# A change to a kernel

A Trainium2 kernel in raw Bass. Each change is traced through the code before it is run; then its result is given, and at the end why.

## The inputs

From the reference program:

~~~python
D_MODEL = 1024
BATCH = 1
SEQ = 256
DEPTH = 1
DEC_BATCH = 1
DEC_SEQ = 64
PAST_LEN = 512
CHUNK = 64
HEAD_DIM = 64
MIX_DIM = D_MODEL
ATT_DIM = MIX_DIM // 2
N_HEADS = ATT_DIM // HEAD_DIM
N_KV_HEADS = max(1, N_HEADS // 4)
Q_PER_KV = N_HEADS // N_KV_HEADS
KV_DIM = N_KV_HEADS * HEAD_DIM
CONV_DIM = MIX_DIM - ATT_DIM
CONV_W = 3
WINDOW = 128
WIN_CHUNKS = WINDOW // CHUNK
IN_DIM = ATT_DIM + 2 * KV_DIM + 3 * CONV_DIM
SPLITS = (ATT_DIM, ATT_DIM + KV_DIM, ATT_DIM + 2 * KV_DIM,
          ATT_DIM + 2 * KV_DIM + CONV_DIM, ATT_DIM + 2 * KV_DIM + 2 * CONV_DIM)
N_EXPERTS = 32
TOP_K = 4
D_FF = D_MODEL
SWIGLU_LIMIT = 7.0
SWIGLU_ALPHA = 1.702
ROW_BLOCK = 128
EPS = 1e-6
NEG = -1e30
kernel_name = 'hybrid_swa_sink_shortconv_moe_stream_step'
_drawn_inputs = setup_inputs
def setup_inputs(seed: int = 0) -> dict:
    key = jax.random.key(seed)
    ks = jax.random.split(key, 19)
    win_cache = min(WINDOW, PAST_LEN)
    def nrm(k, shape, scale=1.0):
        return jax.random.normal(k, shape, jnp.float32) * scale
    return {
        'x_prompt': nrm(ks[0], (BATCH, SEQ, D_MODEL)),
        'x_sample': nrm(ks[1], (DEC_BATCH, DEC_SEQ, D_MODEL)),
        'cache_k': nrm(ks[2], (DEPTH, DEC_BATCH, win_cache, N_KV_HEADS, HEAD_DIM)),
        'cache_v': nrm(ks[3], (DEPTH, DEC_BATCH, win_cache, N_KV_HEADS, HEAD_DIM)),
        'state_conv': nrm(ks[4], (DEPTH, DEC_BATCH, CONV_W - 1, CONV_DIM)),
        'norm1_g': 1.0 + nrm(ks[5], (DEPTH, D_MODEL), 0.1),
        'w_in': nrm(ks[6], (DEPTH, D_MODEL, IN_DIM), D_MODEL ** -0.5),
        'q_norm_g': 1.0 + nrm(ks[7], (DEPTH, HEAD_DIM), 0.1),
        'k_norm_g': 1.0 + nrm(ks[8], (DEPTH, HEAD_DIM), 0.1),
        'sinks': nrm(ks[9], (DEPTH, N_HEADS), 1.0),
        'conv_w': nrm(ks[10], (DEPTH, CONV_W, CONV_DIM), CONV_W ** -0.5),
        'w_out': nrm(ks[11], (DEPTH, MIX_DIM, D_MODEL), MIX_DIM ** -0.5),
        'norm2_g': 1.0 + nrm(ks[12], (DEPTH, D_MODEL), 0.1),
        'w_router': nrm(ks[13], (DEPTH, D_MODEL, N_EXPERTS), D_MODEL ** -0.5),
        'b_router': nrm(ks[14], (DEPTH, N_EXPERTS), 0.01),
        'w_gu': nrm(ks[15], (DEPTH, N_EXPERTS, D_MODEL, 2 * D_FF), D_MODEL ** -0.5),
        'b_gu': nrm(ks[16], (DEPTH, N_EXPERTS, 2 * D_FF), 0.01),
        'w_down': nrm(ks[17], (DEPTH, N_EXPERTS, D_FF, D_MODEL), D_FF ** -0.5),
        'b_down': nrm(ks[18], (DEPTH, N_EXPERTS, D_MODEL), 0.01),
    }
def setup_inputs(seed=0):
    import zlib
    import numpy as np
    out = dict(_drawn_inputs(seed))
    spreads = {}
    factors = {'q_norm_g': 2.719, 'sinks': 8.0, 'b_gu': 8.0, 'b_down': 8.0}
    for name, (base, spread) in spreads.items():
        noise = np.random.default_rng([zlib.crc32(name.encode()), seed]).standard_normal(out[name].shape)
        drawn = base * np.exp(spread * noise) if base else spread * noise
        out[name] = __import__('jax').numpy.asarray(drawn.astype(out[name].dtype))
    for name, factor in factors.items():
        out[name] = (out[name] * factor).astype(out[name].dtype)
    return out
~~~

## The kernel

This version passes the check below. Parts that the changes do not touch are left out, as marked.

~~~python
from contextlib import ExitStack
import concourse.bass as bass
from concourse import mybir
ALU = mybir.AluOpType
ACT = mybir.ActivationFunctionType
AX = mybir.AxisListType
F32 = mybir.dt.float32
F32R = mybir.dt.float32r
I32 = mybir.dt.int32
P = 128
CHUNK = 64
HEAD_DIM = 64
TOP_K = 4
# ... lines 14 to 16 left out
CAP = 64
NO_LOGIT = 3.0e38
def hybrid_layer_kernel(nc, x_prompt, x_sample, cache_k, cache_v, state_conv, norm1_g, w_in, q_norm_g,
# ... lines 20 to 22 left out
    SEQ, D = x_prompt.shape[1:]
    DEC = x_sample.shape[1]
# ... lines 25 to 27 left out
    KV = NKV * HEAD_DIM
    ATT = NH * HEAD_DIM
    CONV = conv_w.shape[2]
    CW = conv_w.shape[1]
    WIN = cache_k.shape[2]
    NE = w_router.shape[2]
    FF = w_down.shape[2]
    KT = D // P
    FT = FF // P
    CT = CONV // P
    TOK = SEQ + DEC
    NT = 3
    TT = [(0, P), (P, P), (2 * P, DEC)]
    HALF = D // 2
    QT = ATT // P
    NCH = TOK // CHUNK
    SAMPLE = NCH - 1
    MIX = (ATT + CONV) // P
# ... lines 46 to 49 left out
    GUC, DNC = KT, FT * D // FLAT
    CH = GUC + DNC
    FPC = FLAT // D
# ... lines 53 to 57 left out
    with ctx:
        def sb(name, shape, dt=F32):
            return ctx.enter_context(nc.sbuf_tensor(name, shape, dt))
        class Region:
# ... lines 62 to 66 left out
            def put(self, name, *shape, dt=F32, at=None, rows=P):
                size = 4
                for d in shape:
                    size *= d
                at = self.at if at is None else at
                assert at % 32 == 0 and at + size <= self.size, (self.name, name, at + size)
                self.at = at + -(-size // 32) * 32
                return nc.alloc_sbuf_tensor_at(name, [rows, *shape], dt, offset=self.base + at)
        def sem(name):
            return ctx.enter_context(nc.semaphore(name))
# ... lines 77 to 83 stand in the diff
        ring = ring_region.put("ring", RING, FLAT)
        FREE_SLOTS = 2
        w_qkv = ring_region.put("w_qkv", KT, QKV, at=FREE_SLOTS * SLOT)
        QKV_SLOTS = ring_region.at // SLOT
        w_chc = ring_region.put("w_chc", KT, 2 * CONV)
        w_b = ring_region.put("w_b", KT, CONV)
        BCH_SLOTS = ring_region.at // SLOT
        w_o = ring_region.put("w_o", MIX, D)
        mixT = ring_region.put("mixT", MIX, TOK)
        uT = ring_region.put("uT", CT, UW)
        bias_rows = ring_region.put("bias_rows", 2 * FF, rows=NE, at=15 * SLOT)
        work_region = Region("work_region", 39936)
# ... lines 96 to 101 left out
        oh = work_region.put("oh", NT, 2, CAP)
# ... lines 103 to 109 left out
        v_nat = work_region.put("v_nat", NT, KV, at=0)
        k_out = work_region.put("k_out", 2, KV)
        ck_nat = work_region.put("ck_nat", KV)
        cv_nat = work_region.put("cv_nat", KV)
        vec_rows = work_region.put("vec_rows", P, rows=NV)
# ... lines 115 to 128 stand in the diff
        before = sb("before", [P, P])
        head_ones = sb("head_ones", [P, P])
# ... lines 131 to 136 stand in the diff
        b_guT = sb("b_guT", [P, 2 * FT, NE])
        x = sb("x", [P, NT, D])
        hn = sb("hn", [P, NT, D])
        ckT = sb("ckT", [P, P])
# ... lines 141 to 143 left out
        u_out = probsT[0:CW - 1, :, :]
        smx = sb("smx", [P, 8, 4])
        st = sb("st", [P, 4, NT])
        lg = sb("lg", [P, NT, NE])
        top8 = sb("top8", [P, NT, 8])
        top4 = sb("top4", [P, NT, 8])
        left = sb("left", [P, NT, NE])
        sel = sb("sel", [P, NT, NE])
        neg_top = sb("neg_top", [P, NT])
        gates = sb("gates", [P, NT, NE])
        gsum = sb("gsum", [P, NT])
        rank = sb("rank", [P, NT, NE])
        counts = sb("counts", [P, NE], I32)
        most = sb("most", [P, 1])
        most_i = sb("most_i", [P, 1], I32)
# ... lines 159 to 161 left out
        first_marked = sem("first_marked")
        b_down_in, sink_in, router_in = sem("b_down_in"), sem("sink_in"), sem("router_in")
        vec_in, bias_in, ck_in, cv_in = (sem(n) for n in ("vec_in", "bias_in", "ck_in", "cv_in"))
        chunk_in = [sem(f"chunk_in{q}") for q in range(RING)]
        chunk_used = sem("chunk_used")
        kv_stored = sem("kv_stored")
        y_stored = sem("y_stored")
        zeroed, consts, eps_set, heads_set = sem("zeroed"), sem("consts"), sem("eps_set"), sem("heads_set")
        router_set, conv_pad = sem("router_set"), sem("conv_pad")
        x_sumsq, x_std, x_rstd, x_scaled = (sem(n) for n in ("x_sumsq", "x_std", "x_rstd", "x_scaled"))
        vec_turned, vec_ready = sem("vec_turned"), sem("vec_ready")
        bias_turned, bias_ready = sem("bias_turned"), sem("bias_ready")
        x_turned, xnT_ready = sem("x_turned"), sem("xnT_ready")
# ... lines 175 to 180 stand in the diff
            "sink_set", "scores_done", "smx_step", "smx_neg", "exp_done", "probs_ready"))
        probs_turned, probsT_ready, att_done, att_mixed = (sem(n) for n in (
            "probs_turned", "probsT_ready", "att_done", "att_mixed"))
        k_turned, k_out_ready, u_turned, u_out_ready = (sem(n) for n in (
# ... lines 185 to 191 stand in the diff
        rows_moved, round_set = sem("rows_moved"), sem("round_set")
        gates_turned, gatesT_ready = sem("gates_turned"), sem("gatesT_ready")
        oh_ready, ohg_step, ohg_ready, oh_turned, gate_ready, ohT_ready = (sem(n) for n in (
            "oh_ready", "ohg_step", "ohg_ready", "oh_turned", "gate_ready", "ohT_ready"))
        gathered, xT_front, xT_back = sem("gathered"), sem("xT_front"), sem("xT_back")
        hn_padded = sem("hn_padded")
        g_copied, u_copied, gu_turned = sem("g_copied"), sem("u_copied"), sem("gu_turned")
        g_biased, g_ready, u_biased, u_clipped, sig_ready, gs_ready, he_ready = (sem(n) for n in (
            "g_biased", "g_ready", "u_biased", "u_clipped", "sig_ready", "gs_ready", "he_ready"))
        yh_ready, yl_ready = sem("yh_ready"), sem("yl_ready")
        scattered, last_but_one, added, y_ready = (sem(n) for n in ("scattered", "last_but_one", "added", "y_ready"))
# ... lines 203 to 206 left out
        SS_BANK = [6, 7]
        BCH_BANK = [3, 4, 5]
        SC = ps[:, 6:8, :].rearrange("p a (b k) -> p (a b) k", b=2)
# ... lines 210 to 219 stand in the diff
                return ps[:, 0:2, :].rearrange("p a (k t) -> p (a k) t", t=n)
            return ps[:, 3, :].rearrange("p (k t) -> p k t", t=n)
        def gu_banks(j):
            return ps[:, 0:4, :] if j == 0 else ps[:, 4:8, :]
# ... lines 224 to 230 stand in the diff
        GT = ps[0:NE, 7, 0:NT * P]
        Y_LAST = ps[:, 4:6, :]
        LAST_BANK = [2, 3, 0, 1, 6, 7]
# ... lines 234 to 242 left out
        NTH = {ec: n for n, ec in enumerate(ORDER)}
# ... lines 244 to 251 left out
        def key_window(c):
            if c == SAMPLE:
                return 0, WIN + DEC
            first = max(0, c - WIN // CHUNK)
            return (first % 2) * CHUNK, (c + 1 - first) * CHUNK
        def features(part, f):
            m, a = f // FPC, f % FPC
            first = part * FF + m * FPC * P + a
# ... lines 260 to 281 left out
        def _(sp):
            def load(e, c, slot, arrived):
                src = gu_dram[e, c] if c < GUC else dn_dram[e, c - GUC]
# ... lines 285 to 288 left out
            sp.wait_ge(bias_in, 16)
            sp.wait_ge(sink_in, 16)
            sp.dma_start(w_chc[:, :, :], in_dram[:, :, QKV + CONV:IN_DIM]).then_inc(wch_in, 16)
            sp.dma_start(w_b[:, :, :], in_dram[:, :, QKV:QKV + CONV]).then_inc(wb_in, 16)
# ... lines 293 to 296 left out
            sp.dma_start(w_o[:, QT:MIX, :],
                         w_out[0, ATT:ATT + CONV, :].rearrange("(j p) n -> p j n", p=P)).then_inc(wo_in, 16)
            for n, (e, c) in enumerate(ORDER):
                if n == FREE_SLOTS:
# ... lines 301 to 308 stand in the diff
            def store_y(told, base, times):
                for t, (_, n) in enumerate(TT):
                    sp.wait_ge(told, base + 2 * (t + 1))
                    dst = y_prompt[0, t * P:(t + 1) * P, :] if t < 2 else y_sample[0]
                    sp.dma_start(dst, x[0:n, t, :]).then_inc(y_stored, 16)
                sp.wait_ge(y_stored, 16 * NT * times)
            store_y(added, 2 * NT * (PAIRS - 2), 1)
            def again(n, e):
                sp.wait_ge(chunk_used, n * CH + ALL - CH)
# ... lines 318 to 324 stand in the diff
            pool.memset(ones[:, :], 1.0).then_inc(zeroed, 1)
            pool.wait_ge(zeroed, 2)
            pool.affine_select(out=ident[:, :], in_=ident[:, :], compare_op=ALU.not_equal, fill=1.0,
# ... lines 328 to 334 stand in the diff
            pool.memset(hn[DEC:P, NT - 1, :], 0.0).then_inc(hn_padded, 1)
            roll = WIN - DEC
            rows_of = lambda a: a[0, 0].rearrange("t h d -> t (h d)")
            pool.wait_ge(ck_in, 16)
            pool.dma_start(rows_of(new_k_sample)[0:roll, :], ck_nat[DEC:WIN, :]).then_inc(kv_stored, 16)
            pool.wait_ge(cv_in, 16)
            pool.dma_start(rows_of(new_v_sample)[0:roll, :], cv_nat[DEC:WIN, :]).then_inc(kv_stored, 16)
            pool.wait_ge(v_ready, 2)
            pool.dma_start(rows_of(new_v_prompt), v_nat[:, 1, :]).then_inc(kv_stored, 16)
            pool.dma_start(rows_of(new_v_sample)[roll:WIN, :], v_nat[0:DEC, 2, :]).then_inc(kv_stored, 16)
            pool.wait_ge(k_out_ready, 2)
            pool.dma_start(rows_of(new_k_prompt), k_out[:, 0, :]).then_inc(kv_stored, 16)
            pool.dma_start(rows_of(new_k_sample)[roll:WIN, :], k_out[0:DEC, 1, :]).then_inc(kv_stored, 16)
            pool.wait_ge(bch_done, 3 * CT)
# ... lines 349 to 359 stand in the diff
            pe.wait_ge(consts, 3)
            for t, (_, n) in enumerate(TT):
                pe.wait_ge(x_scaled, t + 1)
                per = KT // len(XT_BANK[t])
                for k in range(KT):
                    out = ps[:, XT_BANK[t][k // per], (k % per) * n:(k % per + 1) * n]
# ... lines 366 to 372 stand in the diff
            def turn_biases():
                pe.wait_ge(bias_in, 16)
                for f in range(2 * FT):
                    last = nc.tensor.transpose(ps[:, 6, f * NE:(f + 1) * NE], bias_rows[:, features(f // FT, f % FT)],
                                               ident[0:NE, 0:NE])
                last.then_inc(bias_turned, 1)
            pe.wait_ge(xnT_ready, len(TT) + 2)
# ... lines 380 to 390 left out
            for i in range(1 + QT):
                if i == 2:
                    pe.wait_ge(vec_ready, 2)
                for k in range(KT):
                    cols = w_qkv[:, k, ATT:ATT + KV] if i == 0 else w_qkv[:, k, (i - 1) * P:i * P]
# ... lines 396 to 442 left out
            def attend(c):
# ... lines 444 to 450 left out
                for b in range(4):
                    g, jp = b // 2, b % 2
                    cols = slice(g * HEAD_DIM, (g + 1) * HEAD_DIM)
# ... lines 454 to 465 left out
            for n in range(3 * CT):
# ... lines 467 to 485 left out
                if n % 2 == 0:
                    if n // 2 >= 1:
                        turn_probs(n // 2 - 1)
                    if n // 2 < NCH:
                        scores(n // 2)
                elif n >= 3:
# ... lines 492 to 538 stand in the diff
                    for t in tiles:
                        last = mm(out[:, k, 0:experts * CAP], hn[:, t, k * P:(k + 1) * P],
# ... lines 541 to 566 stand in the diff
                    last = nc.tensor.transpose(GT[:, t * P:(t + 1) * P], gates[:, t, :], ident[:, :])
                last.then_inc(gates_turned, 1)
            def gate_up(j, k):
                first, second = NTH[(2 * j, k)], NTH[(2 * j + 1, k)]
                for n in (first, second):
                    pe.wait_ge(chunk_in[n % RING], arrivals(n))
                for n in range(FLAT // 512):
                    cols = slice(n * 512, (n + 1) * 512)
# ... lines 575 to 580 left out
            def down(j, m, hid=he, out=Y):
                first, second = NTH[(2 * j, GUC + m)], NTH[(2 * j + 1, GUC + m)]
                for n in (first, second):
                    pe.wait_ge(chunk_in[n % RING], arrivals(n))
                for a in range(FPC):
                    for half in range(2):
                        f = FPC * m + a
                        cols = slice(a * D + half * HALF, a * D + (half + 1) * HALF)
# ... lines 589 to 607 left out
            def scatter(j, u):
                t, half = u // 2, u % 2
                cols = slice(half * HALF, (half + 1) * HALF)
                for y in (y_hi, y_lo):
                    last = mm(ps[:, half, :], ohT[:, t * P:(t + 1) * P], y[:, cols],
                              start=(y is y_hi), stop=(y is y_lo and j != BIASED), skip_group_check=True)
                if j == BIASED:
                    last = mm(ps[:, half, :], gatesT[:, t * P:(t + 1) * P], b_dn[:, cols], start=False, stop=True,
                              skip_group_check=True)
# ... lines 617 to 627 stand in the diff
                        if j == 1:
                            turn_gu(1, gu_banks(0))
                    if k in (1, 3, 5) and j >= 2:
                        if k == 1:
                            pe.wait_ge(ohT_ready, j - 1)
                            pe.wait_ge(yl_ready, j - 1)
                            if j - 2 == BIASED:
                                pe.wait_ge(gatesT_ready, 1)
# ... lines 636 to 725 left out
        def _(act):
            A = nc.scalar.activation
            rows = vec_rows
            act.dma_start(rows[V_G1:V_G1 + KT, :], norm1_g.rearrange("l (k p) -> (l k) p", p=P)).then_inc(vec_in, 16)
            act.dma_start(rows[V_CONV:V_CONV + CW * CT, :],
                           conv_w.rearrange("l w (c p) -> (l w c) p", p=P)).then_inc(vec_in, 16)
            for g in range(2):
# ... lines 733 to 740 stand in the diff
            act.wait_ge(eps_set, 1)
            for t, (_, n) in enumerate(TT):
# ... lines 743 to 745 left out
                A(junk[0:n, :], x[0:n, t, :], ACT.Square, accum_out=st[0:n, 0, t:t + 1]).then_inc(x_sumsq, 1)
# ... lines 747 to 749 left out
            def square_head(i):
                act.wait_ge(qk_done, i + 1)
                A(qk_sq[:, i, :], ps[:, QK_BANK[i], 0:TOK], ACT.Square).then_inc(qk_squared, 1)
# ... lines 753 to 784 left out
            for n in range(3 * CT):
                if n % 3 == 0:
                    act.wait_ge(bch_done, n + 1)
                    if n:
                        act.wait_ge(u_ready, n // 3)
                    nc.scalar.copy(c_sb[:, :], ps[:, BCH_BANK[0], 0:TOK]).then_inc(c_copied, 1)
                if n % 2 == 0:
                    if n // 2 >= 1:
                        copy_probsT(n // 2 - 1)
                    if n // 2 < NCH:
                        exps(n // 2)
                elif n == 1:
# ... lines 797 to 829 stand in the diff
            def copy_g(banks):
                nc.scalar.copy(gu_sb[:, 0:FF], banks[:, 0:2, :].rearrange("p a n -> p (a n)")).then_inc(g_copied, 1)
            def sigmoid(told, j):
                act.wait_ge(g_ready, told)
                A(xT[j % 2][:, :, :], ge[:, :, :], ACT.Sigmoid, scale=ALPHA).then_inc(sig_ready, 1)
            def scale_y(told, rows):
# ... lines 836 to 846 stand in the diff
                    act.wait_ge(chunk_used, used_up_to(2 * j - 3, CH - 1))
                    act.wait_ge(scattered, 2 * NT * (j - 2))
# ... lines 849 to 874 left out
        def _(dve):
# ... lines 876 to 878 left out
            V.memset(head_ones[:, :], 0.0).then_inc(heads_set, 1)
            dve.wait_ge(heads_set, 1)
# ... lines 881 to 887 stand in the diff
                dve.wait_ge(x_std, t + 1)
                V.reciprocal(st[0:n, 2, t:t + 1], st[0:n, 1, t:t + 1]).then_inc(x_rstd, 1)
                dve.wait_ge(x_rstd, t + 1)
                V.tensor_scalar(hn[0:n, t, :], x[0:n, t, :], st[0:n, 2, t:t + 1], None, ALU.mult
                                ).then_inc(x_scaled, 1)
            dve.wait_ge(vec_turned, 2)
            V.tensor_copy(vec[:, :], ps[:, B_VEC, 0:NV]).then_inc(vec_ready, 1)
            V.tensor_copy(ckT[:, :], ps[:, B_VEC, P:2 * P]).then_inc(vec_ready, 1)
            dve.wait_ge(vec_ready, 1)
            for t, (t0, n) in enumerate(TT):
                dve.wait_ge(x_turned, t + 1)
                per = KT // len(XT_BANK[t])
                for i, bank in enumerate(XT_BANK[t]):
                    g = vec[:, V_G1 + i * per:V_G1 + (i + 1) * per].unsqueeze(2).to_broadcast([P, per, n])
                    V.tensor_tensor(xnT[:, i * per:(i + 1) * per, t0:t0 + n],
# ... lines 903 to 909 stand in the diff
                dve.wait_ge(head_rstd, i + 1)
                if i == 0:
                    V.scalar_tensor_tensor(out=kT[:, :], in0=ps[:, QK_BANK[i], 0:TOK], scalar=vec[:, V_KG:V_KG + 1],
                                           in1=qk_sq[:, i, :], op0=ALU.mult, op1=ALU.mult).then_inc(qk_ready, 1)
                    continue
                for a in range(2):
                    head = 2 * (i - 1) + a
                    g, j = head // (NH // NKV), head % (NH // NKV)
                    src = slice(a * HEAD_DIM, (a + 1) * HEAD_DIM)
# ... lines 919 to 978 left out
            for n in range(3 * CT):
# ... lines 980 to 983 left out
                if n % 2 == 0 and n // 2 < NCH:
                    softmax(n // 2)
                if n % 2 == 1 and n >= 3:
                    c = (n - 3) // 2
# ... lines 988 to 1002 stand in the diff
            n_route = [0]
            def then(ins):
                n_route[0] += 1
                ins.then_inc(route, 1)
                dve.wait_ge(route, n_route[0])
# ... lines 1008 to 1058 stand in the diff
                    row_ids[:, :].unsqueeze(1).unsqueeze(1).to_broadcast([P, NT, experts, CAP]),
                    rank[:, :, bass.ds(e, experts)].unsqueeze(3).to_broadcast([P, NT, experts, CAP]), ALU.is_equal)
            def mark_gates(told, e, experts=2):
# ... lines 1062 to 1066 left out
                dve.wait_ge(ohg_step, told)
# ... lines 1068 to 1079 left out
            def gate_and_up(told, banks, e, experts=2):
                each = 2 * CAP // experts
                def biased(part, to):
                    to_e = to[:, :, :].rearrange("p f (s c) -> p f s c", c=each)
                    bias = b_guT[:, part * FT:(part + 1) * FT, bass.ds(e, experts)].unsqueeze(3)
# ... lines 1085 to 1095 left out
            def hidden(told, j, to=he):
# ... lines 1097 to 1100 left out
                dve.wait_ge(gs_ready, told)
                V.scalar_tensor_tensor(out=to[:, :, :], in0=ue[:, :, :], scalar=1.0, in1=sg[:, :, :],
                                       op0=ALU.add, op1=ALU.mult).then_inc(he_ready, 1)
            def split_yl(told, rows):
                dve.wait_ge(yh_ready, told)
                V.scalar_tensor_tensor(out=y_lo[:, :], in0=rows.rearrange("p a n -> p (a n)"),
                                       scalar=gate_row[:, 0:1], in1=y_hi[:, :],
                                       op0=ALU.mult, op1=ALU.subtract).then_inc(yl_ready, 1)
            def add_rows(base, u, bank):
                t, half = u // 2, u % 2
                _, m = TT[t]
# ... lines 1112 to 1123 stand in the diff
                    if j >= 2:
                        dve.wait_ge(chunk_used, used_up_to(2 * j - 3, CH - 1))
                    hidden(j, j - 1)
# ... lines 1127 to 1206 left out
~~~

## The check

Each version is built for the chip and then run in the instruction-level simulator with its race detector on. The run must end, and the outputs must be finite and agree with the reference within bounds. A version can fail by a data race, a semaphore race, a deadlock, NaN or inf, wrong values, a read of memory that it has not written, or a refusal by the build. The simulator fills memory that was never written with NaN and refuses most reads of bytes that still belong to an earlier tile.

## Change 1, to the kernel above

~~~diff
--- before.py
+++ after.py
@@ -77,7 +77,8 @@
         ps = ctx.enter_context(nc.psum_tensor("ps", [P, 8, 512], F32))
         V_G1, V_CONV, V_QG, V_KG = 0, KT, KT + CW * CT, KT + CW * CT + 1
         V_STATE = V_KG + 1
-        NV = V_STATE + (CW - 1) * CT
+        V_G2 = V_STATE + (CW - 1) * CT
+        NV = V_G2 + KT
         UW = SEQ + DEC + 2 * (CW - 1)
         SLOT = FLAT * 4
         ring_region = Region("ring_region", RING * SLOT)
@@ -115,14 +116,13 @@
         junk_h = work_region.put("junk_h", D, at=4096)
         xnT = work_region.put("xnT", KT, TOK, at=8192)
         w_rt = work_region.put("w_rt", KT, NE)
-        sel_sum = work_region.put("sel_sum", NT + 1, NE)
         qT = work_region.put("qT", NCH, NH // NKV, CHUNK, at=20480)
         kT = work_region.put("kT", TOK)
         c_sb = work_region.put("c_sb", TOK)
         probsT = work_region.put("probsT", 2, 512, at=28672)
         qk_sq = work_region.put("qk_sq", 1 + QT, TOK, at=32768)
         junk = work_region.put("junk", D, at=28672)
-        hnT = work_region.put("hnT", KT, P, at=8192)
+        hT = work_region.put("hT", KT, P, at=8192)
         g2 = work_region.put("g2", D)
         ident = sb("ident", [P, P])
         ones = sb("ones", [P, P])
@@ -131,6 +131,7 @@
         row_ids = sb("row_ids", [P, CAP])
         eps = sb("eps", [P, 1])
         vec = sb("vec", [P, NV])
+        u_last = sb("u_last", [P, 2, CT, CW - 1])
         sink_row = sb("sink_row", [P, NH])
         sink = sb("sink", [P, NH // 2])
         b_rt = sb("b_rt", [P, NE])
@@ -175,6 +176,7 @@
         qk_done, qk_squared, head_ss, head_std, head_rstd, qk_ready = (sem(n) for n in (
             "qk_done", "qk_squared", "head_ss", "head_std", "head_rstd", "qk_ready"))
         v_done, v_ready = sem("v_done"), sem("v_ready")
+        u_kept, conv_stored, wo_used = sem("u_kept"), sem("conv_stored"), sem("wo_used")
         bch_done, c_copied, u_ready, cv_step, conv_mixed = (sem(n) for n in (
             "bch_done", "c_copied", "u_ready", "cv_step", "conv_mixed"))
         sink_set, scores_done, smx_step, smx_neg, exp_done, probs_ready = (sem(n) for n in (
@@ -185,7 +187,8 @@
             "k_turned", "k_out_ready", "u_turned", "u_out_ready"))
         out_done, h_ready, h_sumsq, h_std, h_rstd, hn_ready = (sem(n) for n in (
             "out_done", "h_ready", "h_sumsq", "h_std", "h_rstd", "hn_ready"))
-        hn_turned, hnT_ready, logits_done = sem("hn_turned"), sem("hnT_ready"), sem("logits_done")
+        h_turned, hT_ready, logits_done = sem("h_turned"), sem("hT_ready"), sem("logits_done")
+        router_scaled, counted = sem("router_scaled"), sem("counted")
         route, top_ready, gexp_done, sel_ready, ranked, rank_ready = (sem(n) for n in (
             "route", "top_ready", "gexp_done", "sel_ready", "ranked", "rank_ready"))
         counts_ready = sem("counts_ready")
@@ -210,10 +213,12 @@
         PT = ps[:, 0:2, :]
         AO = ps[:, 2, 0:256]
         KO = ps[:, 2, 256:512].rearrange("p (a n) -> p a n", a=2)
-        OUT_BANK = [(3, 4), (5, 6), (7, 2)]
+        OUT_BANK = [(3, 4), (5, 6)]
+        OUT_LAST = [ps[0:DEC, 7, :], ps[DEC:2 * DEC, 2, :]]
         LG = ps[:, 3:3 + NT, 0:NE]
         RK = ps[:, 6, 0:2 * NE].rearrange("p (t e) -> p t e", t=2)
-        RK_LAST = ps[:, 4, 0:2 * NE].rearrange("p (t e) -> p t e", t=2)
+        RK_LAST = ps[:, 7, 0:NE].unsqueeze(1)
+        COUNTS = ps[:, 6, 2 * NE:3 * NE]
         def turned_h(t):
             n = TT[t][1]
             if t < 2:
@@ -224,7 +229,7 @@
         def by_feature(banks):
             return banks.rearrange("p a n -> p (a n)").rearrange("p (a f c) -> p a f c", a=2, c=2 * CAP)
         def gathered_banks(j):
-            first = (0, 4)[j] if j < 2 else 2
+            first = 4 if j < 2 else 2
             return ps[:, first:first + 2, :].rearrange("p a n -> p (a n)").rearrange("p (k c) -> p k c", c=2 * CAP)
         Y = ps[:, 2:4, :]
         OT = ps[:, 1, :]
@@ -301,8 +306,11 @@
                     sp.wait_ge(v_done, 1)
                 if n == QKV_SLOTS:
                     sp.wait_ge(bch_done, 3 * CT)
-                if n == BCH_SLOTS:
+                if BCH_SLOTS <= n < BCH_SLOTS + MIX // 2 - 1:
+                    sp.wait_ge(wo_used, 2 * (n - BCH_SLOTS + 1))
+                if n == BCH_SLOTS + MIX // 2 - 1:
                     sp.wait_ge(out_done, 2 * NT)
+                    sp.wait_ge(u_kept, 2)
                 if n >= RING:
                     sp.wait_ge(chunk_used, n - RING + 1)
                 load(e, c, n % RING, chunk_in[n % RING])
@@ -318,7 +326,8 @@
                 for c in range(CH):
                     load(e, c, c, chunk_in[c])
             further_rounds(sp, again, at_end=lambda: store_y(y_ready, 0, 2))
-            sp.wait_ge(kv_stored, 8 * 16)
+            sp.wait_ge(kv_stored, 6 * 16)
+            sp.wait_ge(conv_stored, 2 * 16)
         @block.gpsimd
         def _(pool):
             pool.memset(ident[:, :], 0.0).then_inc(zeroed, 1)
@@ -328,7 +337,7 @@
                                base=0, pattern=[[-1, P]], channel_multiplier=1).then_inc(consts, 1)
             pool.affine_select(out=before[:, :], in_=ones[:, :], compare_op=ALU.is_gt, fill=0.0,
                                base=0, pattern=[[1, P]], channel_multiplier=-1).then_inc(consts, 1)
-            pool.iota(row_ids[:, :], pattern=[[1, CAP]], base=0, channel_multiplier=0,
+            pool.iota(row_ids[:, :], pattern=[[1, CAP]], base=1, channel_multiplier=0,
                       allow_small_or_imprecise_dtypes=True).then_inc(consts, 1)
             pool.dma_start(bias_rows[:, :], b_gu[0]).then_inc(bias_in, 16)
             pool.wait_ge(consts, 3)
@@ -349,11 +358,11 @@
             pool.dma_start(g2[:, :], norm2_g.to_broadcast([P, D])).then_inc(router_in, 16)
             pool.dma_start(b_rt[:, :], b_router.to_broadcast([P, NE])).then_inc(router_in, 16)
             pool.dma_start(w_rt[:, :, :], w_router.rearrange("l (k p) e -> p (l k) e", p=P)).then_inc(router_in, 16)
-            pool.wait_ge(u_out_ready, 2)
-            pool.dma_start(new_conv_prompt[0, 0], u_out[:, 0, :]).then_inc(kv_stored, 16)
-            pool.dma_start(new_conv_sample[0, 0], u_out[:, 1, :]).then_inc(kv_stored, 16)
             pool.wait_ge(counts_ready, 2)
             pool.dma_start(b_dn[:, :], b_down[0]).then_inc(b_down_in, 16)
+            pool.wait_ge(u_out_ready, 2)
+            pool.dma_start(new_conv_prompt[0, 0], u_out[:, 0, :]).then_inc(conv_stored, 16)
+            pool.dma_start(new_conv_sample[0, 0], u_out[:, 1, :]).then_inc(conv_stored, 16)
         @block.tensor
         def _(pe):
             mm = nc.tensor.matmul
@@ -366,7 +375,7 @@
                     last = nc.tensor.transpose(out, hn[0:n, t, k * P:(k + 1) * P], ident[0:n, 0:n])
                 last.then_inc(x_turned, 1)
                 if t == 0:
-                    pe.wait_ge(vec_in, 16 * 7)
+                    pe.wait_ge(vec_in, 16 * 8)
                     nc.tensor.transpose(ps[:, B_VEC, 0:NV], vec_rows[:, :], ident[0:NV, 0:NV]).then_inc(vec_turned, 1)
                     pe.wait_ge(ck_in, 16)
                     nc.tensor.transpose(ps[:, B_VEC, P:2 * P], ck_nat[:, :], ident[:, :]).then_inc(vec_turned, 1)
@@ -492,47 +501,60 @@
                     attend((n - 3) // 2)
                 else:
                     turn_keys()
-            pe.wait_ge(u_ready, CT)
-            pe.wait_ge(probsT_ready, NCH)
-            for s, at in enumerate((SEQ, UW - (CW - 1))):
-                for j in range(CT):
-                    last = nc.tensor.transpose(ps[0:CW - 1, s, j * P:(j + 1) * P], uT[:, j, at:at + CW - 1],
-                                               ident[:, :])
-            last.then_inc(u_turned, 1)
             pe.wait_ge(wo_in, 48)
-            def project_out(t, halves=(0, 1), tiles=range(MIX)):
+            def project_out(t, half):
                 t0, n = TT[t]
                 if t == 0:
                     pe.wait_ge(att_mixed, NCH)
                     pe.wait_ge(conv_mixed, CT)
-                for half in halves:
-                    for j in tiles:
-                        last = mm(ps[0:n, OUT_BANK[t][half], :], mixT[:, j, t0:t0 + n],
-                                  w_o[:, j, half * HALF:(half + 1) * HALF], start=(j == 0), stop=(j == MIX - 1))
+                for j in range(MIX):
+                    last = mm(ps[0:n, OUT_BANK[t][half], :], mixT[:, j, t0:t0 + n],
+                              w_o[:, j, half * HALF:(half + 1) * HALF], start=(j == 0), stop=(j == MIX - 1))
+                last.then_inc(out_done, 1)
+            def project_last(tiles):
+                t0, n = TT[NT - 1]
+                for j in tiles:
+                    both = [mm(OUT_LAST[half], mixT[:, j, t0:t0 + n], w_o[:, j, half * HALF:(half + 1) * HALF],
+                               start=(j == 0), stop=(j == MIX - 1)) for half in range(2)]
                     if j == MIX - 1:
-                        last.then_inc(out_done, 1)
-            def logits(t):
+                        both[0].then_inc(out_done, 1)
+                        both[1].then_inc(out_done, 1)
+                    elif j % 2 == 1:
+                        both[0].then_inc(wo_used, 1)
+                        both[1].then_inc(wo_used, 1)
+            def turn_h(t):
                 _, n = TT[t]
-                pe.wait_ge(hn_ready, t + 1)
-                if t == 0:
-                    pe.wait_ge(u_out_ready, 2)
-                    pe.wait_ge(router_in, 48)
-                else:
-                    pe.wait_ge(hnT_ready, t)
+                pe.wait_ge(h_ready, 2 * (t + 1))
+                if t:
+                    pe.wait_ge(hT_ready, t)
                 if t == NT - 1:
                     pe.wait_ge(sel_ready, 1)
                 for k in range(KT):
-                    last = nc.tensor.transpose(turned_h(t)[:, k, :], hn[0:n, t, k * P:(k + 1) * P], ident[0:n, 0:n])
-                last.then_inc(hn_turned, 1)
-                pe.wait_ge(hnT_ready, t + 1)
+                    last = nc.tensor.transpose(turned_h(t)[:, k, :], x[0:n, t, k * P:(k + 1) * P], ident[0:n, 0:n])
+                last.then_inc(h_turned, 1)
+            def logits(t):
+                _, n = TT[t]
+                pe.wait_ge(hT_ready, t + 1)
+                if t == 0:
+                    pe.wait_ge(router_scaled, 1)
                 for k in range(KT):
-                    last = mm(LG[0:n, t, :], hnT[:, k, 0:n], w_rt[:, k, :], start=(k == 0), stop=(k == KT - 1))
+                    last = mm(LG[0:n, t, :], hT[:, k, 0:n], w_rt[:, k, :], start=(k == 0), stop=(k == KT - 1))
                 last.then_inc(logits_done, 1)
-            def ranks(out, counted, t0, nt):
-                mm(out[:, :, :], ones[:, :], sel_sum[:, t0:t0 + counted, :], start=True, stop=False,
-                   skip_group_check=True)
-                mm(out[:, 0:nt, :], before[:, :], sel[:, t0:t0 + nt, :], start=False, stop=True,
-                   skip_group_check=True).then_inc(ranked, 1)
+            def ranks_first():
+                pe.wait_ge(sel_ready, 2)
+                mm(RK[:, :, :], before[:, :], sel[:, 0:2, :], start=True, stop=False, skip_group_check=True)
+                mm(RK[:, 1, :], ones[:, :], sel[:, 0, :], start=False, stop=True, skip_group_check=True
+                   ).then_inc(ranked, 1)
+                for t in range(2):
+                    mm(RK_LAST[:, 0, :], ones[:, :], sel[:, t, :], start=(t == 0), stop=False, skip_group_check=True)
+            def ranks_last():
+                pe.wait_ge(sel_ready, NT)
+                mm(RK_LAST[:, 0, :], before[:, :], sel[:, 2, :], start=False, stop=True, skip_group_check=True
+                   ).then_inc(ranked, 1)
+                for t in range(NT):
+                    last = mm(COUNTS, ones[:, :], sel[:, t, :], start=(t == 0), stop=(t == NT - 1),
+                              skip_group_check=True)
+                last.then_inc(counted, 1)
             def gather(j, half, tiles=range(NT), experts=2):
                 out = gathered_banks(j)
                 for k in range(half * KT // 2, (half + 1) * KT // 2):
@@ -541,26 +563,37 @@
                                   oh[:, t, 0:experts, :].rearrange("p s c -> p (s c)"),
                                   start=(t == 0 and k % (KT // 2) == 0), stop=(t == NT - 1), skip_group_check=True)
                 return last
-            project_out(0)
-            project_out(1)
+            project_out(0, 0)
+            project_out(0, 1)
+            project_out(1, 0)
+            turn_h(0)
+            project_out(1, 1)
             logits(0)
-            project_out(2, (0,))
+            project_last(range(MIX // 2))
+            turn_h(1)
+            project_last(range(MIX // 2, MIX))
             logits(1)
-            project_out(2, (1,), range(MIX // 2))
-            pe.wait_ge(sel_ready, 2)
-            ranks(RK, 2, 0, 2)
-            project_out(2, (1,), range(MIX // 2, MIX))
-            pe.wait_ge(hnT_ready, 2)
+            turn_h(2)
+            ranks_first()
+            logits(2)
             pe.wait_ge(first_marked, 1)
             pe.wait_ge(hn_padded, 1)
-            for half in range(2):
-                gather(0, half, (0, 1))
-            logits(2)
-            pe.wait_ge(sel_ready, NT)
-            ranks(RK_LAST, 2, 2, 1)
+            pe.wait_ge(hn_ready, 2)
+            gather(0, 0, (0, 1))
+            ranks_last()
+            gather(0, 1, (0, 1))
             pe.wait_ge(oh_ready, 1)
+            pe.wait_ge(hn_ready, NT)
             for half in range(2):
                 gather(0, half, (2,)).then_inc(gathered, 1)
+            def turn_u():
+                pe.wait_ge(u_kept, 2)
+                pe.wait_ge(gatesT_ready, 1)
+                for s in range(2):
+                    for j in range(CT):
+                        last = nc.tensor.transpose(ps[0:CW - 1, 6 + s, j * P:(j + 1) * P], u_last[:, s, j, :],
+                                                   ident[:, :])
+                last.then_inc(u_turned, 1)
             def turn_gates():
                 pe.wait_ge(rank_ready, 1)
                 for t in range(NT):
@@ -617,11 +650,14 @@
                 last.then_inc(scattered, 1)
             for j in range(PAIRS):
                 pe.wait_ge(xT_front, j + 1)
-                pe.wait_ge(xT_back, j + 1)
                 if j >= 2:
                     pe.wait_ge(u_biased, j)
                 for k in range(GUC):
+                    if k == KT // 2:
+                        pe.wait_ge(xT_back, j + 1)
                     gate_up(j, k)
+                    if k == 3 and j == 0:
+                        turn_u()
                     if k == 1:
                         if j == 0:
                             turn_gates()
@@ -733,8 +769,9 @@
                 half = slice(g * HEAD_DIM, (g + 1) * HEAD_DIM)
                 act.dma_start(rows[V_QG:V_QG + 1, half], q_norm_g).then_inc(vec_in, 16)
                 act.dma_start(rows[V_KG:V_KG + 1, half], k_norm_g).then_inc(vec_in, 16)
-            act.dma_start(rows[V_STATE:NV, :],
+            act.dma_start(rows[V_STATE:V_G2, :],
                            state_conv.rearrange("l b r (c p) -> (l b r c) p", p=P)).then_inc(vec_in, 16)
+            act.dma_start(rows[V_G2:NV, :], norm2_g.rearrange("l (k p) -> (l k) p", p=P)).then_inc(vec_in, 16)
             act.dma_start(ck_nat[:, :], cache_k[0, 0].rearrange("t h d -> t (h d)")).then_inc(ck_in, 16)
             act.dma_start(cv_nat[:, :], cache_v[0, 0].rearrange("t h d -> t (h d)")).then_inc(cv_in, 16)
             act.dma_start(sink_row[:, :], sinks.to_broadcast([P, NH])).then_inc(sink_in, 16)
@@ -797,33 +834,39 @@
                     act.wait_ge(k_turned, 1)
                     nc.scalar.copy(k_out[:, 0, :], KO[:, 0, :]).then_inc(k_out_ready, 1)
                     nc.scalar.copy(k_out[0:DEC, 1, :], KO[0:DEC, 1, :]).then_inc(k_out_ready, 1)
-            act.wait_ge(u_turned, 1)
-            for s in range(2):
-                nc.scalar.copy(u_out[:, s, :], ps[0:CW - 1, s, :]).then_inc(u_out_ready, 1)
-            def rms_h(t):
+            act.wait_ge(u_ready, CT)
+            for s, at in enumerate((SEQ, UW - (CW - 1))):
+                nc.scalar.copy(u_last[:, s, :, :], uT[:, :, at:at + CW - 1]).then_inc(u_kept, 1)
+            def square_h(t):
                 _, n = TT[t]
                 act.wait_ge(h_ready, 2 * (t + 1))
                 if t:
                     act.wait_ge(h_sumsq, t)
                 A(junk_h[0:n, :], x[0:n, t, :], ACT.Square, accum_out=st[0:n, 0, t:t + 1]).then_inc(h_sumsq, 1)
+            def root_h(t):
+                _, n = TT[t]
                 act.wait_ge(h_sumsq, t + 1)
                 A(st[0:n, 1, t:t + 1], st[0:n, 0, t:t + 1], ACT.Sqrt, bias=eps[0:n, :], scale=1.0 / D
                   ).then_inc(h_std, 1)
-            def copy_hnT(t):
+            def copy_hT(t):
                 _, n = TT[t]
-                act.wait_ge(hn_turned, t + 1)
+                act.wait_ge(h_turned, t + 1)
                 if t:
                     act.wait_ge(logits_done, t)
-                nc.scalar.copy(hnT[:, :, 0:n], turned_h(t)).then_inc(hnT_ready, 1)
-            rms_h(0)
-            rms_h(1)
-            copy_hnT(0)
-            copy_hnT(1)
-            rms_h(2)
-            copy_hnT(2)
-            act.wait_ge(top_ready, NT)
-            for t in range(NT):
-                A(gates[:, t, :], lg[:, t, :], ACT.Exp, bias=neg_top[:, t:t + 1]).then_inc(gexp_done, 1)
+                nc.scalar.copy(hT[:, :, 0:n], turned_h(t)).then_inc(hT_ready, 1)
+            square_h(0)
+            root_h(0)
+            copy_hT(0)
+            square_h(1)
+            root_h(1)
+            copy_hT(1)
+            square_h(2)
+            copy_hT(2)
+            root_h(2)
+            def exp_gates():
+                act.wait_ge(top_ready, NT)
+                for t, (_, n) in enumerate(TT):
+                    A(gates[0:n, t, :], lg[0:n, t, :], ACT.Exp, bias=neg_top[0:n, t:t + 1]).then_inc(gexp_done, 1)
             def copy_xT(told, j):
                 act.wait_ge(gathered, 2 * told - 1)
                 nc.scalar.copy(xT[j % 2][:, 0:KT // 2, :], gathered_banks(j)[:, 0:KT // 2, :]).then_inc(xT_front, 1)
@@ -836,11 +879,16 @@
                 act.wait_ge(gate_ready, told)
                 A(y_hi[:, :], rows.rearrange("p a n -> p (a n)"), ACT.Copy, scale=gate_row[:, 0:1]
                   ).then_inc(yh_ready, 1)
+            act.wait_ge(kv_stored, 6 * 16)
             copy_xT(1, 0)
+            exp_gates()
             for j in range(PAIRS):
                 if j == 0:
                     act.wait_ge(gates_turned, 1)
                     nc.scalar.copy(gatesT[:, :], GT).then_inc(gatesT_ready, 1)
+                    act.wait_ge(u_turned, 1)
+                    for s in range(2):
+                        nc.scalar.copy(u_out[:, s, :], ps[0:CW - 1, 6 + s, :]).then_inc(u_out_ready, 1)
                 if j >= 1:
                     sigmoid(j, j - 1)
                 if j >= 2:
@@ -881,7 +929,8 @@
             for g in range(2):
                 half = slice(g * HEAD_DIM, (g + 1) * HEAD_DIM)
                 V.memset(head_ones[half, half], 1.0).then_inc(heads_set, 1)
-            V.memset(lg[:, :, :], 0.0).then_inc(router_set, 1)
+            V.memset(gates[DEC:P, NT - 1, :], 0.0).then_inc(router_set, 1)
+            V.memset(sel[DEC:P, NT - 1, :], 0.0).then_inc(router_set, 1)
             V.memset(top4[:, :, :], NO_LOGIT).then_inc(router_set, 1)
             V.memset(uT[:, :, 0:CW - 1], 0.0).then_inc(conv_pad, 1)
             for t, (_, n) in enumerate(TT):
@@ -903,7 +952,7 @@
                                     ps[:, bank, 0:per * n].rearrange("p (k t) -> p k t", t=n), g, ALU.mult
                                     ).then_inc(xnT_ready, 1)
             V.tensor_copy(uT[:, :, SEQ + CW - 1:SEQ + 2 * (CW - 1)],
-                          vec[:, V_STATE:NV].rearrange("p (r c) -> p c r", r=CW - 1)).then_inc(conv_pad, 1)
+                          vec[:, V_STATE:V_G2].rearrange("p (r c) -> p c r", r=CW - 1)).then_inc(conv_pad, 1)
             for i in range(1 + QT):
                 dve.wait_ge(head_std, i + 1)
                 V.reciprocal(qk_sq[:, i, :], qk_sq[:, i, :]).then_inc(head_rstd, 1)
@@ -988,15 +1037,18 @@
                     dve.wait_ge(att_done, c + 1)
                     V.tensor_copy(mixT[:, 0:QT, c * CHUNK:(c + 1) * CHUNK],
                                   AO.rearrange("p (j t) -> p j t", t=CHUNK)).then_inc(att_mixed, 1)
+            def add_h(t, half):
+                _, n = TT[t]
+                cols = slice(half * HALF, (half + 1) * HALF)
+                dve.wait_ge(out_done, 2 * t + half + 1 if t < 2 else 2 * NT)
+                out = ps[0:n, OUT_BANK[t][half], :] if t < 2 else OUT_LAST[half]
+                V.tensor_tensor(x[0:n, t, cols], out, x[0:n, t, cols], ALU.add).then_inc(h_ready, 1)
+            def invert_h(t):
+                _, n = TT[t]
+                dve.wait_ge(h_std, t + 1)
+                V.reciprocal(st[0:n, 2, t:t + 1], st[0:n, 1, t:t + 1]).then_inc(h_rstd, 1)
             def norm_h(t):
                 _, n = TT[t]
-                for half in range(2):
-                    cols = slice(half * HALF, (half + 1) * HALF)
-                    dve.wait_ge(out_done, 2 * t + half + 1)
-                    V.tensor_tensor(x[0:n, t, cols], ps[0:n, OUT_BANK[t][half], :], x[0:n, t, cols], ALU.add
-                                    ).then_inc(h_ready, 1)
-                dve.wait_ge(h_std, t + 1)
-                V.reciprocal(st[0:n, 2, t:t + 1], st[0:n, 1, t:t + 1]).then_inc(h_rstd, 1)
                 dve.wait_ge(h_rstd, t + 1)
                 V.scalar_tensor_tensor(out=hn[0:n, t, :], in0=x[0:n, t, :], scalar=st[0:n, 2, t:t + 1],
                                        in1=g2[0:n, :], op0=ALU.mult, op1=ALU.mult).then_inc(hn_ready, 1)
@@ -1008,51 +1060,58 @@
             def choose(t):
                 _, n = TT[t]
                 dve.wait_ge(logits_done, t + 1)
-                then(V.tensor_tensor(lg[0:n, t, :], LG[0:n, t, :], b_rt[0:n, :], ALU.add))
-                then(V.max(top8[:, t, :], lg[:, t, :]))
-                then(V.tensor_copy(top4[:, t, 0:TOP_K], top8[:, t, 0:TOP_K]))
-                V.tensor_scalar(neg_top[:, t:t + 1], top8[:, t, 0:1], -1.0, None, ALU.mult).then_inc(top_ready, 1)
-                then(V.match_replace(left[:, t, :], top4[:, t, :], lg[:, t, :], -NO_LOGIT))
-                then(V.tensor_tensor(sel[:, t, :], left[:, t, :], lg[:, t, :], ALU.not_equal))
-                if n < P:
-                    then(V.memset(sel[n:P, t, :], 0.0))
-                V.tensor_tensor(sel_sum[:, t + 1, :], sel_sum[:, t, :], sel[:, t, :], ALU.add).then_inc(sel_ready, 1)
+                dve.wait_ge(h_rstd, t + 1)
+                then(V.scalar_tensor_tensor(out=lg[0:n, t, :], in0=LG[0:n, t, :], scalar=st[0:n, 2, t:t + 1],
+                                            in1=b_rt[0:n, :], op0=ALU.mult, op1=ALU.add))
+                then(V.max(top8[0:n, t, :], lg[0:n, t, :]))
+                then(V.tensor_copy(top4[0:n, t, 0:TOP_K], top8[0:n, t, 0:TOP_K]))
+                then(V.match_replace(left[0:n, t, :], top4[0:n, t, :], lg[0:n, t, :], -NO_LOGIT))
+                V.tensor_tensor(sel[0:n, t, :], left[0:n, t, :], lg[0:n, t, :], ALU.not_equal).then_inc(sel_ready, 1)
+                V.tensor_scalar(neg_top[0:n, t:t + 1], top8[0:n, t, 0:1], -1.0, None, ALU.mult).then_inc(top_ready, 1)
                 dve.wait_ge(sel_ready, t + 1)
-            def rank_tiles(tiles, told):
+            def rank_tiles(tiles, src, told):
                 dve.wait_ge(ranked, told)
-                src = RK[:, :, :] if told == 1 else RK_LAST[:, 0:1, :]
                 then(V.scalar_tensor_tensor(out=rank[:, tiles, :], in0=src, scalar=1.0, in1=sel[:, tiles, :],
                                             op0=ALU.add, op1=ALU.mult))
-                then(V.tensor_scalar(rank[:, tiles, :], rank[:, tiles, :], -1.0, None, ALU.add))
                 n = tiles.stop - tiles.start
-                for s in range(2):
-                    last = V.tensor_tensor(oh[:, tiles, s, :],
-                                           row_ids[:, :].unsqueeze(1).to_broadcast([P, n, CAP]),
-                                           rank[:, tiles, s:s + 1].to_broadcast([P, n, CAP]), ALU.is_equal)
-                return last
-            dve.wait_ge(router_set, 2)
+                return V.tensor_tensor(oh[:, tiles, :, :],
+                                       row_ids[:, :].unsqueeze(1).unsqueeze(1).to_broadcast([P, n, 2, CAP]),
+                                       rank[:, tiles, 0:2].unsqueeze(3).to_broadcast([P, n, 2, CAP]), ALU.is_equal)
+            dve.wait_ge(router_set, 3)
             dve.wait_ge(router_in, 48)
+            V.tensor_tensor(w_rt[:, :, :], w_rt[:, :, :],
+                            vec[:, V_G2:NV].unsqueeze(2).to_broadcast([P, KT, NE]), ALU.mult).then_inc(router_scaled, 1)
+            add_h(0, 0)
+            add_h(0, 1)
+            add_h(1, 0)
+            invert_h(0)
             norm_h(0)
+            add_h(1, 1)
+            choose(0)
+            invert_h(1)
             norm_h(1)
-            then(V.memset(sel_sum[:, 0, :], 0.0))
-            choose(0)
+            add_h(2, 0)
+            add_h(2, 1)
             choose(1)
-            rank_tiles(slice(0, 2), 1).then_inc(first_marked, 1)
+            rank_tiles(slice(0, 2), RK[:, :, :], 1).then_inc(first_marked, 1)
+            invert_h(2)
+            choose(2)
+            rank_tiles(slice(2, NT), RK_LAST[:, :, :], 2).then_inc(oh_ready, 1)
             norm_h(2)
-            choose(2)
-            dve.wait_ge(gexp_done, NT)
-            then(V.tensor_tensor(gates[:, :, :], gates[:, :, :], sel[:, :, :], ALU.mult))
-            then(V.tensor_reduce(gsum[:, :], gates[:, :, :], AX.X, ALU.add))
-            then(V.memset(gsum[DEC:P, 2:3], 1.0))
-            then(V.reciprocal(gsum[:, :], gsum[:, :]))
-            then(V.tensor_tensor(gates[:, :, :], gates[:, :, :],
-                                 gsum[:, :].unsqueeze(2).to_broadcast([P, NT, NE]), ALU.mult))
-            rank_tiles(slice(2, NT), 2).then_inc(oh_ready, 1)
-            V.tensor_copy(counts[:, :], RK_LAST[:, 1, :]).then_inc(counts_ready, 1)
-            then(V.tensor_reduce(most[:, :], RK_LAST[:, 1, :], AX.X, ALU.max))
-            V.tensor_copy(most_i[:, :], most[:, :]).then_inc(counts_ready, 1)
-            dve.wait_ge(counts_ready, 2)
-            V.memset(smx[:, 0, 0:1], 0.0).then_inc(rank_ready, 1)
+            def finish_routing():
+                dve.wait_ge(gexp_done, NT)
+                then(V.tensor_tensor(gates[:, :, :], gates[:, :, :], sel[:, :, :], ALU.mult))
+                then(V.tensor_reduce(gsum[:, :], gates[:, :, :], AX.X, ALU.add))
+                then(V.memset(gsum[DEC:P, 2:3], 1.0))
+                then(V.reciprocal(gsum[:, :], gsum[:, :]))
+                then(V.tensor_tensor(gates[:, :, :], gates[:, :, :],
+                                     gsum[:, :].unsqueeze(2).to_broadcast([P, NT, NE]), ALU.mult))
+                dve.wait_ge(counted, 1)
+                V.tensor_copy(counts[:, :], COUNTS).then_inc(counts_ready, 1)
+                then(V.tensor_reduce(most[:, :], COUNTS, AX.X, ALU.max))
+                V.tensor_copy(most_i[:, :], most[:, :]).then_inc(counts_ready, 1)
+                dve.wait_ge(counts_ready, 2)
+                V.memset(smx[:, 0, 0:1], 0.0).then_inc(rank_ready, 1)
             def mark(e, experts=2):
                 return V.tensor_tensor(
                     oh[:, :, 0:experts, :],
@@ -1112,12 +1171,16 @@
                 cols = slice(half * HALF, (half + 1) * HALF)
                 dve.wait_ge(scattered, base + u + 1)
                 V.tensor_tensor(x[0:m, t, cols], ps[0:m, bank, :], x[0:m, t, cols], ALU.add).then_inc(added, 1)
-            dve.wait_ge(kv_stored, 8 * 16)
+            dve.wait_ge(kv_stored, 6 * 16)
             copy_xT(1, 0)
             for j in range(PAIRS):
                 if j + 1 < PAIRS:
                     dve.wait_ge(gathered, 2 * (j + 1))
                     mark(2 * j + 2).then_inc(oh_ready, 1)
+                if j == 0:
+                    finish_routing()
+                if j == 2:
+                    dve.wait_ge(conv_stored, 2 * 16)
                 if j == 1:
                     gate_and_up(1, gu_banks(0), 0)
                 if j >= 1:
~~~

### Trace

1. The hunks, in order.
   - V_G2 adds KT vec rows, so NV goes from 30 to 38.
   - `sel_sum` is gone, `hnT` becomes `hT`, and `u_last` is new.
   - New semaphores: `u_kept`, `conv_stored`, `wo_used`, `router_scaled`, `counted`.
   - `OUT_LAST` uses bank 7 (partitions 0-63) and bank 2 (partitions 64-127). `RK_LAST` moves to bank 7, and `COUNTS` is in bank 6.
   - `gathered_banks` gives bank 4 for j = 0 as well as j = 1.
   - SP waits for `wo_used` slot by slot, and the kv count falls from 8 to 6.
   - `row_ids` has base 1. The u_out DMAs come later.
   - PE turns h (from x) instead of hn, splits the last projection, and reorders ranks, gathers and turn_u.
   - In the pair loop the `xT_back` wait moves to k == KT // 2.
   - ACT has a new vec DMA, u_last copies, a split rms and late exp_gates.
   - DVE has new memsets, add_h/invert_h/norm_h, a scaled router, 1-based ranks, a late finish_routing and a `conv_stored` wait at j == 2.

2. Vec rows: does the DMA count fit? There is 1 for g1, 1 for conv, 4 for q/k, 1 for state and 1 for g2, which is 8, and PE waits for `16 * 8`. V_G2 is 8+12+2+8 = 30. The transpose writes columns 0:38 of B_VEC, below ckT at 128. The state copy now ends at V_G2. This closes.

3. Does `wo_used` free the right bytes? With FLAT = 2048 (two D rows, as gate_up's four 512-column pieces suggest), a slot is 8192 bytes and holds w_o for two j. `project_last` increments twice at j = 1, 3, 5, giving 2, 4, 6, and SP waits for 2, 4, 6 at three successive slots. Earlier projections read the same slots but are earlier on PE, and the Trainium skill ("TensorE: Matmul & The Clock Gate") states that MATMULs complete in program order. The fourth slot waits for `out_done` 6 and `u_kept` 2. This closes.

4. Is the last tile's addition legal? `OUT_LAST[1]` is PSUM at partitions 64:128, and the other input is x at 0:64. The quadrant rule concerns two SBUF inputs, and only one input here is SBUF. Only one input is PSUM. DVE waits for `out_done` 6 before either half.

5. PSUM banks through routing:
   - turn_h(0) writes banks 0 and 1 after `att_mixed`, hence after probsT was used.
   - logits(0) writes bank 3. It waits for hT_ready 1, which follows h_ready 2, so bank 3's projection has been read.
   - turn_h(1) waits for h_ready 4, covering banks 5 and 6.
   - turn_h(2) writes bank 3 after sel_ready 1, so LG tile 0 was read. Its h_ready 6 covers banks 7 and 2.
   - ranks_first writes banks 6 and 7 after that.
   - gather(0, 0) writes bank 4 after first_marked, so choose(1) is over.
   - gather(0, 1) writes bank 5 after ranks_last waits for sel_ready 3, so choose(2) has read LG tile 2.
   - COUNTS writes bank 6 after sel_ready 3, which is behind rank_tiles on DVE.
   
   All are ordered.

6. Deadlock test. DVE choose(0) needs logits 1, which needs copy_hT(0), which needs h_ready 2. add_h(2, ·) needs out_done 6, and PE's turn_h(1) before it needs only h_ready 4 and hT_ready 1. invert_h(2) needs root_h(2), behind copy_hT(2), which needs logits_done 2 and turn_h(2). ranks_first needs only sel_ready 2. norm_h(2) comes after rank 2, and PE waits for hn_ready 3 only afterwards. exp_gates follows copy_xT(1, 0), and finish_routing waits for it after gathered 2. No cycle appears.

7. Values. The logits become rstd · (h · (g2·w)) + b, the same quantity. Rank is (count + 1)·sel, with 0 for unselected, and row_ids starts at 1, so 0 never matches. In tile 2, rows 64-127 of sel and gates are zeroed, with `router_set` 3 for three memsets. RK tile 1 gets before·sel1 + ones·sel0, and RK_LAST adds tiles 0 and 1 by ones. COUNTS sums all three. These are right.

8. u_out: ACT writes it after u_turned, from banks 6 and 7. turn_u waits for gatesT_ready, so GT in bank 7 was read, and COUNTS was read before rank_ready. Pool stores after u_out_ready, and DVE waits for conv_stored at j == 2. What overlays u_out before that is in left-out lines.

9. The pair loop, j = 0. Gathered rows lie in bank 4 (k 0..3) and bank 5 (k 4..7). gate_up for pair 0 uses `gu_banks(0)` = banks 0:4. PE now starts with only `pe.wait_ge(xT_front, j + 1)`; k = 0..3 reads only the front of xT. The back copy by DVE reads bank 5, which pair 0's gate_up does not write. turn_gates at k = 1 waits for rank_ready, later on DVE than that copy, before further work. Pair 0 is sound.

10. j = 1. `first = 4 if j < 2 else 2` puts gathered pair 1 in banks 4 and 5, and `gu_banks(1)` is `ps[:, 4:8, :]`. gate_up(1, 0) streams `FLAT // 512` = 4 column pieces, one per bank, so its n = 1 piece goes to bank 5. The gate_up output line is left out, but turn_gu and gate_and_up use `gu_banks(0)` for pair 0 during j = 1, which leaves 4:8 for the running pair. Who still reads bank 5? The front copy on ACT waits for `2 * told - 1` = 3 and reads bank 4. The back half, in bank 5, reports `xT_back` and is DVE's copy.

11. Is DVE's back copy ordered before gate_up(1, 0)? The old code waited for `xT_back` 2 before the k loop. The new code waits at k == 4, after gate_up(1, 0..3) has been issued. Ahead of the k loop, `u_biased` is waited only from j = 2. xT_front 2 is an ACT event that does not depend on DVE's copy. turn_gates and its rank_ready belong to j = 0, before that copy in DVE's order. The chunk_in waits concern DMA. No printed wait supplies the order, so a TensorE write to bank 5 is unordered with a VectorE read of it. The Trainium skill (PSUM page) calls such same-bank access by two engines a collision, and the read could also lose its data.

12. j = 2 and later: gathered banks are 2 and 3, gate_up's are 4:8, so the later wait does no harm. Only pair 1 is exposed.

13. Forecast: routing, ranks and the ring hand-over close. The moved `xT_back` wait leaves bank 5 of pair 1 shared by PE's write and DVE's read with no order, on every build. The race detector should report that first. The remaining doubt is the left-out gate_up output line and tail of the loop.

Verdict before the run: it fails with a data race (chance of passing: 14 in 100).

### Result

The version failed with a data race.

~~~text
PsumBankConflict: PSUM bank conflict (core 0): PE WRITE(ps) and the earlier DVE READ(ps) both use PSUM bank 5, partitions 0-31, and nothing orders them: the earlier instruction is DVE instruction #153 and engine PE is only synchronized with DVE instructions through #152.
Prior Instruction I-5488 : DVE TensorCopy wait:S[gathered]>=4 out=[dt.float32@xT1_58_set+512:[[1024, 128], [1, 512]]] in=[dt.float32@ps_set+2560:[[4096, 128], [1, 512]]]  update:S[xT_back]++1
Current Instruction I-1665 :  PE Matmult out=[dt.float32@ps_set+2560:[[4096, 64], [1, 512]]] in=[dt.float32@ring_49_set+33280:[[34816, 128], [1, 512]], dt.float32@xT1_58_set:[[1024, 128], [1, 64]]] start_tensor_calc=True stop_tensor_calc=False tile_size=(128, 64) tile_position=(0, 0) 
~~~

## Trying a fix

Steps 10 and 11 found this fault: DVE #153 (I-5488) is pair 1's back copy, updating `xT_back`; PE's I-1665 is gate_up's bank 5 write, with DVE known only through #152. Pair 1 needs its `xT_back` wait before its first gate_up; other pairs keep the later one.

~~~diff
--- before.py
+++ after.py
@@ -651,4 +651,6 @@
             for j in range(PAIRS):
                 pe.wait_ge(xT_front, j + 1)
+                if j == 1:
+                    pe.wait_ge(xT_back, j + 1)
                 if j >= 2:
                     pe.wait_ge(u_biased, j)
~~~

Waiting for `xT_back` 2 orders the bank 5 read before every gate_up of pair 1, as the passing kernel did, so the wait adds no cycle. The repeated wait at k == KT // 2 is then already satisfied. Pair 0 writes banks 0 to 3, and pairs from 2 on gather into banks 2 and 3. The remaining risk is a later fault in left-out lines: what overlays `u_out`, or the further rounds' use of `gathered_banks`. Chance of passing: 80 in 100.

The patched version passed the check.

The run confirms that the early `xT_back` wait for pair 1 closes the race, and that the later wait holds for pair 0 and for the pairs from 2 on; the patched version was not run on a chip. The patch cures the fault. It gives up, for pair 1 alone, the overlap of DVE's back copy with the first two `gate_up` calls. The forecast's doubts about `u_out` and the further rounds rested on left-out lines, and the run reported no fault there.

## Why change 1 failed

The rule that decides is in the Trainium skill's PSUM page: two engines on one bank × quadrant must be ordered. By that page, a TensorE write overlapping a VectorE read raises an error and mostly gives the reader wrong data. The passing kernel had the same bank overlap for pair 1, and its `xT_back` wait before the k loop protected it. The outputs on a chip are at risk when the two accesses overlap in time, and also when the write comes before the read, since both use the same bytes of bank 5.

The trace in hindsight. The forecast was right, and by the true cause. Step 11 decided it, with step 10 supplying the banks. Step 10 inferred `gate_up`'s output banks for pair 1 from `gu_banks(0)` being read for pair 0, because the output line is left out; the message settles bank 5. Step 12's banks for later pairs rest on the same inference. The patched version keeps the later wait for those pairs, so its pass bears out that only pair 1 was exposed. Step 8's overlay of u_out rested on left-out lines; the patched version's run found no fault there.

To carry over. When a wait for a copy out of PSUM is moved deeper into a matmul loop, check the bank that the copy reads against the banks that the earlier trips write, for each pair separately, besides checking which operand half those trips read.
